# A change to a kernel

A Trainium2 kernel in Tile for eight cores. Each change is traced through the code before it is run; then its result is given, and at the end why.

## The inputs

From the reference program:

~~~python
D_MODEL = 1024
BATCH = 1
SEQ = 1024
DEPTH = 1
HEAD_DIM = 64
BLOCK = 128
RMS_EPS = 1e-6
SUBLN_EPS = 1e-5
A_HEADS = 4
A_QK = A_HEADS * 2 * HEAD_DIM
A_WIDTH = A_HEADS * 2 * HEAD_DIM
B_HEADS = 8
B_KV_HEADS = 2
B_GROUP = B_HEADS // B_KV_HEADS
B_WIDTH = B_HEADS * HEAD_DIM
B_KV = B_KV_HEADS * HEAD_DIM
WINDOW = 128
C_HEADS = 8
C_WIDTH = C_HEADS * HEAD_DIM
N_BRANCH = 3
SPLITS = (A_QK, A_QK, A_WIDTH, A_WIDTH,
          B_WIDTH, B_KV, B_KV, B_WIDTH,
          C_WIDTH, C_WIDTH, C_WIDTH, C_HEADS, C_WIDTH,
          N_BRANCH * D_MODEL)
D_IN = sum(SPLITS)
kernel_name = "hybrid_diff_swa_fox_gated_block"
_drawn_inputs = setup_float32
def setup_float32(seed: int = 0) -> dict:
    key = jax.random.key(0)
    ks = jax.random.split(key, 16)
    f32 = jnp.float32
    nrm = lambda k, shape: jax.random.normal(k, shape, dtype=f32)
    return {
        "x": nrm(ks[0], (BATCH, SEQ, D_MODEL)),
        "norm_gain": 1.0 + 0.05 * nrm(ks[1], (DEPTH, D_MODEL)),
        "w_in": nrm(ks[2], (DEPTH, D_MODEL, D_IN)) * D_MODEL ** -0.5,
        "b_forget": 0.1 * nrm(ks[3], (DEPTH, C_HEADS)),
        "lambda_q1": 0.1 * nrm(ks[4], (DEPTH, HEAD_DIM)),
        "lambda_k1": 0.1 * nrm(ks[5], (DEPTH, HEAD_DIM)),
        "lambda_q2": 0.1 * nrm(ks[6], (DEPTH, HEAD_DIM)),
        "lambda_k2": 0.1 * nrm(ks[7], (DEPTH, HEAD_DIM)),
        "subln_gain": 1.0 + 0.05 * nrm(ks[8], (DEPTH, 2 * HEAD_DIM)),
        "sinks": 0.5 * nrm(ks[9], (DEPTH, B_HEADS)),
        "w_up_a": nrm(ks[10], (DEPTH, A_WIDTH, D_MODEL)) * A_WIDTH ** -0.5,
        "w_up_b": nrm(ks[11], (DEPTH, B_WIDTH, D_MODEL)) * B_WIDTH ** -0.5,
        "w_up_c": nrm(ks[12], (DEPTH, C_WIDTH, D_MODEL)) * C_WIDTH ** -0.5,
        "w_o": nrm(ks[13], (DEPTH, D_MODEL, D_MODEL)) * D_MODEL ** -0.5,
        "final_gain": 1.0 + 0.05 * nrm(ks[14], (D_MODEL,)),
    }
def setup_float32(seed=0):
    import zlib
    import numpy as np
    out = dict(_drawn_inputs(seed))
    spreads = {}
    factors = {'b_forget': 5.764,
     'lambda_k1': 7.219,
     'lambda_q2': 7.594,
     'lambda_k2': 2.919,
     'subln_gain': 4.479,
     'sinks': 8.0}
    for name, (base, spread) in spreads.items():
        noise = np.random.default_rng([zlib.crc32(name.encode()), seed]).standard_normal(out[name].shape)
        drawn = base * np.exp(spread * noise) if base else spread * noise
        out[name] = __import__('jax').numpy.asarray(drawn.astype(out[name].dtype))
    for name, factor in factors.items():
        out[name] = (out[name] * factor).astype(out[name].dtype)
    return out
def setup_inputs():
    return {k: jnp.asarray(v).astype(jnp.bfloat16) for k, v in setup_float32(0).items()}
~~~

## The kernel

This version passes the check below.

~~~python
import numpy as np
import ml_dtypes
import concourse.bass as bass
import concourse.tile as tile
from concourse import libnrt, mybir
BF = mybir.dt.bfloat16
F32 = mybir.dt.float32
ALU = mybir.AluOpType
ACT = mybir.ActivationFunctionType
AX = mybir.AxisListType
GROUPS = [list(range(8))]
NEG = -1.0e30
O_QA, O_KA, O_VA, O_GA = 0, 512, 1024, 1536
O_QB, O_KB, O_VB, O_GB = 2048, 2560, 2688, 2816
O_QC, O_KC, O_VC, O_FC, O_GC, O_GM = 3328, 3840, 4352, 4864, 4872, 5384
def input_shard_spec():
    return {"x": (None, ("core_a", "core_b", "hbm"), None)}
def _tables():
    p = np.arange(128)[:, None]
    f = np.arange(128)[None, :]
    rel = np.arange(1024)[None, :] - 896.0
    rel = np.where(rel > p, NEG, rel)
    big = rel.astype(np.float32)
    masks = np.concatenate([np.where(f > p, NEG, 0.0), p <= f], axis=1)
    j = np.arange(256)[None, :]
    dist = p - j + 128
    tb = np.where((dist >= 0) & (dist < 128), -dist, NEG)
    tb0 = tb.copy()
    tb0[:, :128] = NEG
    tabb = np.stack([tb0] + [tb] * 7)
    slope = np.array([[2.0 ** (-2.0 * (r // 2 + 1))] for r in range(8)], np.float32)
    bf = ml_dtypes.bfloat16
    return big, masks.astype(bf), tabb.astype(bf), slope, np.eye(128).astype(bf)
def kernel(tc, ins, outs):
    nc = tc.nc
    big_np, masks_np, tabb_np, slope_np, ident_np = _tables()
    big_d = nc.inline_tensor(big_np, name="c_big")
    masks_d = nc.inline_tensor(masks_np, name="c_masks")
    tabb_d = nc.inline_tensor(tabb_np, name="c_tabb")
    slope_d = nc.inline_tensor(slope_np, name="c_slope")
    ident_d = nc.inline_tensor(ident_np, name="c_ident")
    out = outs[0]
    w_in = ins["w_in"][0].rearrange("(c p) n -> p c n", p=128)
    pid_s = nc.sync.partition_id()
    with (
        tc.sbuf_pool(name="const", bufs=1) as cp,
        tc.sbuf_pool(name="work", bufs=2) as wp,
        tc.psum_pool(name="ps", bufs=1) as pp,
        nc.allow_non_contiguous_dma(reason="column slices"),
        nc.allow_low_precision(reason="bf16 operands"),
    ):
        V, S, G, T = nc.vector, nc.scalar, nc.gpsimd, nc.tensor
        def ct(shape, dt, name, tag=None):
            return cp.tile(shape, dt, name=name, tag=tag or name)
        def after(ins, *others, sync=True):
            cls = mybir.DependencyClass.Sync if sync else mybir.DependencyClass.NoSync
            for o in others:
                tc.add_manual_dep(ins.ins, o.ins.name, mybir.DependencyInfo(cls, mybir.DependencyReason.DATA))
            return ins
        def chain(prev, ins):
            if prev is not None:
                after(ins, prev, sync=False)
            return ins
        x_sb = ct([128, 1024], BF, "x_sb")
        nc.sync.dma_start(out=x_sb[:], in_=ins["x"][0])
        gain = ct([128, 1024], BF, "gain")
        nc.sync.dma_start(out=gain[:], in_=ins["norm_gain"][0].partition_broadcast(128))
        ident = ct([128, 128], BF, "ident")
        nc.gpsimd.dma_start(out=ident[:], in_=ident_d[:, :])
        wv = ct([128, 8, 129], BF, "wv")
        for k, off in enumerate((O_VA, O_VC)):
            nc.sync.dma_start(out=wv[:, :, k * 64:(k + 1) * 64], in_=w_in[:, :, bass.ds(pid_s * 64 + off, 64)])
        nc.sync.dma_start(out=wv[:, :, 128:129], in_=w_in[:, :, bass.ds(pid_s + O_FC, 1)])
        bfor = ct([128, 1], BF, "bfor")
        nc.sync.dma_start(out=bfor[:], in_=ins["b_forget"][0:1, bass.ds(pid_s, 1)].partition_broadcast(128))
        wqk = ct([128, 8, 256], BF, "wqk")
        nc.sync.dma_start(out=wqk[:, :, 0:64], in_=w_in[:, :, bass.ds(pid_s * 64 + O_KA, 64)])
        warm = ct([128, 512], BF, "warm")
        V.memset(warm[:], 0.0)
        ones = ct([128, 128], F32, "ones")
        G.memset(ones[:], 1.0)
        vs = ct([128, 3, 8, 64], BF, "vs")
        mhalf = ct([128, 4], F32, "mhalf")
        G.memset(mhalf[:], -0.5)
        def warmup(count):
            for _ in range(count):
                psw = pp.tile([128, 512], F32, name="sa", tag="sa", bufs=2)
                T.matmul(psw[:], lhsT=warm[:, 0:128], rhs=warm[:], start=True, stop=True)
        warmup(8)
        junk = wp.tile([128, 1024], BF, name="junk", tag="junk", bufs=1)
        ss = ct([128, 2], F32, "ss")
        S.activation(junk[:, 0:512], x_sb[:, 0:512], ACT.Square, accum_out=ss[:, 0:1])
        V.tensor_tensor_reduce(junk[:, 512:1024], x_sb[:, 512:1024], x_sb[:, 512:1024], 1.0, 1024e-6, ALU.mult, ALU.add, ss[:, 1:2])
        ms = ct([128, 1], F32, "ms")
        msl = V.tensor_tensor(ms[:], ss[:, 0:1], ss[:, 1:2], ALU.add)
        xg = wp.tile([128, 1024], BF, name="xg", tag="jk2")
        after(V.tensor_tensor(xg[:], x_sb[:], gain[:], ALU.mult), msl, sync=False)
        rstd = ct([128, 1], F32, "rstd")
        G.tensor_tensor(rstd[:], ms[:], mhalf[:, 0:1], ALU.pow)
        xn = wp.tile([128, 1024], BF, name="xn", tag="jk2")
        for k in range(2):
            V.tensor_scalar(xn[:, k * 512:k * 512 + 512], xg[:, k * 512:k * 512 + 512], rstd[:], 32.0, ALU.mult, ALU.mult)
        ht = ct([128, 8, 128], BF, "ht")
        htf = ht[:].rearrange("p c s -> p (c s)")
        for k, nm in enumerate(("pst", "po", "mm", "mm")):
            pst = pp.tile([128, 256], BF, name=nm, tag=nm, bufs=2 if nm == "mm" else 1)
            for c in range(2):
                T.transpose(pst[:, c * 128:(c + 1) * 128], xn[:, (k * 2 + c) * 128:(k * 2 + c + 1) * 128], ident[:])
            (S.copy if k % 2 else V.tensor_copy)(htf[:, k * 256:k * 256 + 256], pst[:])
        warmup(8)
        hta_t = ct([128, 4, 8, 2, 128], BF, "hta", tag="hta")
        hta = [hta_t[:, k] for k in range(4)]
        hold = ct([128, 1], F32, "hold")
        with tc.collective(replica_groups=GROUPS, shared_outs=[h[:] for h in hta], sems=4) as cc:
            incs = []
            for k in range(4):
                incs.append(cc.remote_dma_broadcast_einops(
                    hta[k][:].rearrange("p r c s -> p r (c s)"), htf[:, k * 256:(k + 1) * 256],
                    remote_sem=cc.sems[k], repeat="R p f -> S p R f"))
            held = tc.keep_in_program_order(G.memset(hold[:], 0.0))
            for k in range(4):
                cc.wait_inc(cc.sems[k], incs[k], acquire=[hta[k][:]])
        def load(dst, src):
            return after(nc.sync.dma_start(out=dst, in_=src), held)
        def hx(sb, c):
            return hta[c // 2][:, sb, c % 2, :]
        for k, off in ((1, O_KC), (2, O_QA), (3, O_QC)):
            load(wqk[:, :, k * 64:(k + 1) * 64], w_in[:, :, bass.ds(pid_s * 64 + off, 64)])
        slope = ct([128, 1], F32, "slope")
        load(slope[:], slope_d[bass.ds(pid_s, 1), :].partition_broadcast(128))
        rel = ct([128, 1024], F32, "rel")
        load(rel[:], big_d[:, :])
        masks = ct([128, 256], BF, "masks")
        load(masks[:], masks_d[:, :])
        maskq, triub = masks[:, 0:128], masks[:, 128:256]
        tabb = ct([128, 256], BF, "tabb")
        load(tabb[:], tabb_d[bass.ds(pid_s, 1), :, :].rearrange("o p n -> (o p) n"))
        sink = ct([128, 8], BF, "sink")
        load(sink[:], ins["sinks"][0].partition_broadcast(128))
        htp = ct([128, 4, 256], BF, "htp")
        for k in range(4):
            nc.sync.dma_start(out=htp[:, k, :], in_=hta[k][:].rearrange("p r c s -> p r (c s)")[:, bass.ds((pid_s + 7) % 8, 1), :].rearrange("p o f -> p (o f)"))
        wkvb = ct([128, 8, 256], BF, "wkvb")
        load(wkvb[:], w_in[:, :, O_KB:O_KB + 256])
        wqb = ct([128, 8, 512], BF, "wqb")
        load(wqb[:], w_in[:, :, O_QB:O_QB + 512])
        wg = ct([128, 8, 576], BF, "wg")
        for k, off in enumerate((O_GA, O_GB, O_GC)):
            load(wg[:, :, 384 + k * 64:448 + k * 64], w_in[:, :, bass.ds(pid_s * 64 + off, 64)])
        for b in (2, 1, 0):
            load(wg[:, :, b * 128:(b + 1) * 128], w_in[:, :, bass.ds(pid_s * 128 + O_GM + b * 1024, 128)])
        wup = {}
        for nm in ("b", "c", "a"):
            wup[nm] = ct([128, 4, 1024], BF, "wup_" + nm)
            load(wup[nm][:], ins["w_up_" + nm][0].rearrange("(c p) n -> p c n", p=128))
        wo = ct([128, 8, 1024], BF, "wo")
        for half in range(2):
            load(wo[:, half * 4:half * 4 + 4, :], ins["w_o"][0].rearrange("(c p) n -> p c n", p=128)[:, half * 4:half * 4 + 4, :])
        lam4 = ct([128, 4, 64], BF, "lam4")
        for k, nm in enumerate(("lambda_q1", "lambda_k1", "lambda_q2", "lambda_k2")):
            load(lam4[:, k, :], ins[nm][0].partition_broadcast(128))
        subg = ct([128, 128], BF, "subg")
        load(subg[:], ins["subln_gain"][0].partition_broadcast(128))
        fgain = ct([128, 1024], BF, "fgain", tag="gain")
        load(fgain[:], ins["final_gain"][:].partition_broadcast(128))
        def mm_tile():
            return pp.tile([128, 512], F32, name="mm", tag="mm", bufs=2)
        fz = ct([128, 8], F32, "fz")
        def sc_tile(nm):
            return pp.tile([128, 512], F32, name=nm, tag=nm, bufs=2)
        psv = [sc_tile(nm)[:].rearrange("p (b n) -> p b n", b=2) for nm in ("sa", "sa", "sc", "sc")]
        for kh in range(4):
            for sb in range(8):
                for c in range(2):
                    T.matmul(psv[sb // 2][:, sb % 2, 0:129], lhsT=hta[kh][:, sb, c, :], rhs=wv[:, kh * 2 + c, :],
                             start=kh == 0 and c == 0 and sb % 2 == 0, stop=kh == 3 and c == 1 and sb % 2 == 1)
        for g in range(4):
            V.tensor_scalar(fz[:, g * 2:g * 2 + 2], psv[g][:, :, 128], bfor[:], None, ALU.add)
            S.copy(vs[:, 0:2, g * 2:g * 2 + 2, :].rearrange("p s b d -> p b s d"),
                   psv[g][:, :, 0:128].rearrange("p b (s d) -> p b s d", s=2))
        with tc.collective(replica_groups=GROUPS, shared_outs=[vs[:, 2]], sems=1, stream="pair") as cc:
            for arm in tc.SwitchCoreId([mybir.EngineType.Pool]):
                peer = libnrt.logical_to_physical_core_id(arm.logical ^ 1, arm.node_id_4)
                sib = libnrt.CoreAddress.from_physical(peer)
                mask = libnrt.get_dma_mask_from_physical(arm.pa.phys, peer)
                cc.remote_dma(vs[:, 2], vs[:, 0], remote_sem=cc.sems[0], pid=sib.pnc, routing_id=sib.rid, dma_engine_mask=mask)
            cc.wait_inc(cc.sems[0], mask.bit_count(), acquire=[vs[:, 2]])
        qT = ct([128, 1024], BF, "qT")
        kT = ct([128, 1024], BF, "kT")
        kts = []
        def qk(half):
            for w, dst in ((0, kT), (128, qT)):
                ps = mm_tile()
                for c in range(8):
                    T.matmul(ps[:].rearrange("p (a b) -> p a b", a=4), lhsT=wqk[:, c, w:w + 128],
                             rhs=hta[c // 2][:, half * 4:half * 4 + 4, c % 2, :], start=c == 0, stop=c == 7)
                if w:
                    S.mul(dst[:, half * 512:half * 512 + 512], ps[:], 0.125)
                else:
                    kts.append(V.tensor_copy(dst[:, half * 512:half * 512 + 512], ps[:]))
        accm = ct([128, 2, 8], F32, "accm")
        rsum = ct([128, 2, 8], F32, "rsum")
        snd = ct([128, 8, 192], BF, "snd")
        mxl = []
        probs = {}
        def scores(i):
            n = (i + 1) * 128
            sr = [wp.tile([128, 1024], F32, name="sr", tag="sr", bufs=3) for _ in range(2)]
            for lo in range(0, n, 512):
                hi = min(n, lo + 512)
                w, last = hi - lo, hi == n
                psa, psc = sc_tile("sa"), sc_tile("sc")
                prev = None
                for ps, r in ((psc, 64), (psa, 0)):
                    prev = chain(prev, T.matmul(ps[:, 0:w], lhsT=qT[r:r + 64, i * 128:(i + 1) * 128], rhs=kT[r:r + 64, lo:hi], start=True, stop=not (last and r)))
                if last:
                    chain(prev, T.matmul(psc[:, w - 128:w], lhsT=ident[:], rhs=maskq, start=False, stop=True))
                for h, ps, bias in ((0, psa, biasa[:, 1024 - n + lo:1024 - n + hi]), (1, psc, cneg[:, lo:hi])):
                    acc = accm[:, h, i:i + 1]
                    mxl.append(V.tensor_tensor_reduce(sr[h][:, lo:hi], ps[:, 0:w], bias, -1.0, acc if lo else 3.0e38, ALU.add, ALU.min, acc))
            for h in range(2):
                pr = wp.tile([128, 1024], BF, name="pr", tag="pr", bufs=3)
                S.activation(pr[:, 0:n], sr[h][:, 0:n], ACT.Exp, bias=accm[:, h, i:i + 1], scale=-1.0, accum_out=rsum[:, h, i:i + 1])
                probs[i, h] = pr
        def attend(i):
            n = (i + 1) * 128
            po = pp.tile([128, 3, 64], F32, name="po", tag="po")
            for h, slots in ((0, ((0, 0), (1, 2))), (1, ((2, 1),))):
                pst = pp.tile([128, 1024], BF, name="pst", tag="pst")
                for j in range(i + 1):
                    T.transpose(pst[:, j * 128:(j + 1) * 128], probs[i, h][:, j * 128:(j + 1) * 128], ident[:])
                pt = wp.tile([128, 1024], BF, name="pt", tag="pt", bufs=3)
                V.tensor_copy(pt[:, 0:n], pst[:, 0:n])
                for k, slot in slots:
                    for j in range(i + 1):
                        T.matmul(po[:, k, :], lhsT=pt[:, j * 128:(j + 1) * 128], rhs=vs[:, slot, j, :], start=j == 0, stop=j == i)
            rc = wp.tile([128, 2], F32, name="rc", tag="rc")
            V.reciprocal(rc[:], rsum[:, :, i])
            V.tensor_scalar(snd[:, i, 0:128].rearrange("p (s d) -> p s d", s=2), po[:, 0:2, :], rc[:, 0:1], None, ALU.mult)
            V.tensor_scalar(snd[:, i, 128:192], po[:, 2, :], rc[:, 1:2], None, ALU.mult)
        gs1 = ct([128, 8, 192], BF, "gs1")
        gs2 = ct([128, 8, 384], BF, "gs2")
        def gab(k):
            ps = pp.tile([128, 2, 192], F32, name="mm", tag="mm", bufs=2)
            for sb in range(2):
                for c in range(8):
                    T.matmul(ps[:, sb, :], lhsT=hx(k * 2 + sb, c), rhs=wg[:, c, 384:576], start=c == 0, stop=c == 7)
            tg = wp.tile([128, 2, 192], BF, name="tg", tag="tg")
            S.activation(tg[:], ps[:], ACT.Tanh, scale=0.5)
            V.scalar_tensor_tensor(gs1[:, k * 2:k * 2 + 2, :], tg[:], 1.0, ps[:], ALU.add, ALU.mult)
        def gm(b, half):
            ps = mm_tile()
            for c in range(8):
                T.matmul(ps[:].rearrange("p (a b) -> p a b", a=4), lhsT=wg[:, c, b * 128:(b + 1) * 128],
                         rhs=hta[c // 2][:, half * 4:half * 4 + 4, c % 2, :], start=c == 0, stop=c == 7)
            S.activation(gs2[:, half * 4:half * 4 + 4, b * 128:(b + 1) * 128],
                         ps[:].rearrange("p (a b) -> p a b", a=4), ACT.Tanh, scale=0.5)
        def proj_bq():
            ps = mm_tile()
            for t in range(4):
                for c in range(8):
                    T.matmul(ps[:, t * 128:(t + 1) * 128], lhsT=wqb[:, c, t * 128:(t + 1) * 128], rhs=ht[:, c, :], start=c == 0, stop=c == 7)
            S.mul(qbT[:].rearrange("p t s -> p (t s)"), ps[:], 0.125)
        def proj_bkv():
            ps = mm_tile()
            for blk, src in ((0, htp[:].rearrange("p k (c s) -> p (k c) s", c=2)), (1, ht[:])):
                for c in range(8):
                    T.matmul(ps[:, blk * 128:(blk + 1) * 128], lhsT=wkvb[:, c, 0:128], rhs=src[:, c, :], start=c == 0, stop=c == 7)
                for c in range(8):
                    T.matmul(ps[:, 256 + blk * 128:256 + (blk + 1) * 128], lhsT=src[:, c, :], rhs=wkvb[:, c, 128:256], start=c == 0, stop=c == 7)
            for kv in range(2):
                for dup in range(2):
                    S.copy(kbT[dup * 64:dup * 64 + 64, kv, :], ps[kv * 64:kv * 64 + 64, 0:256])
            S.copy(vb[:].rearrange("p b k -> p (b k)"), ps[:, 256:512])
        def attend_b(yb_ps, hh):
            pst = pp.tile([128, 1024], BF, name="pst", tag="pst")
            for k in range(8):
                h, blk = hh * 4 + k // 2, k % 2
                T.transpose(pst[:, k * 128:(k + 1) * 128], pb[:, h, blk * 128:(blk + 1) * 128], ident[:])
            ptb = wp.tile([128, 1024], BF, name="pt", tag="pt", bufs=3)
            S.copy(ptb[:], pst[:])
            for k in range(8):
                h, blk = hh * 4 + k // 2, k % 2
                T.matmul(yb_ps[:, h * 64:(h + 1) * 64], lhsT=ptb[:, k * 128:(k + 1) * 128],
                         rhs=vb[:, blk, hh * 64:(hh + 1) * 64], start=blk == 0, stop=blk == 1)
        qbT = ct([128, 4, 128], BF, "qbT")
        kbT = ct([128, 2, 256], BF, "kbT")
        vb = ct([128, 2, 128], BF, "vb")
        qk(0)
        nab = ct([128, 8], F32, "nab")
        V.scalar_tensor_tensor(nab[:], fz[:], -1.0, fz[:], ALU.mult, ALU.min)
        ea = ct([128, 8], F32, "ea")
        S.activation(ea[:], nab[:], ACT.Exp)
        la = ct([128, 8], F32, "la")
        S.activation(la[:], ea[:], ACT.Ln, bias=1.0)
        nlogf = ct([128, 8], F32, "nlogf")
        mz = ct([128, 8], F32, "mz")
        V.tensor_scalar(mz[:], fz[:], 0.0, None, ALU.min)
        after(V.tensor_tensor(nlogf[:], la[:], mz[:], ALU.subtract), kts[0], sync=False)
        lhi = ct([128, 8], BF, "lhi")
        V.tensor_copy(lhi[:], nlogf[:])
        llo = ct([128, 8], BF, "llo")
        V.tensor_tensor(llo[:], nlogf[:], lhi[:], ALU.subtract)
        incl = ct([128, 8], F32, "incl")
        V.tensor_tensor_scan(incl[:], ones[:, 0:8], nlogf[:], 0.0, ALU.mult, ALU.add)
        excl = ct([128, 8], F32, "excl")
        V.tensor_tensor(excl[:], incl[:], nlogf[:], ALU.subtract)
        pse = pp.tile([128, 8], F32, name="po", tag="po")
        T.matmul(pse[:], lhsT=ones[:], rhs=excl[:], start=True, stop=True)
        offc = ct([128, 8], F32, "offc")
        V.tensor_copy(offc[:], pse[:])
        cneg = ct([128, 1024], F32, "cneg")
        for half in range(2):
            ps = sc_tile("sa")
            for b in range(4):
                blk = half * 4 + b
                for k, part in enumerate((lhi, llo)):
                    T.matmul(ps[:, b * 128:(b + 1) * 128], lhsT=part[:, blk:blk + 1].to_broadcast([128, 128]),
                             rhs=triub, start=k == 0, stop=k == 1)
            V.tensor_tensor(cneg[:, half * 512:half * 512 + 512].rearrange("p (b k) -> p b k", b=4),
                            ps[:].rearrange("p (b k) -> p b k", b=4),
                            offc[:, half * 4:half * 4 + 4].unsqueeze(2).to_broadcast([128, 4, 128]), ALU.add)
        biasa = rel
        G.tensor_scalar(rel[:], rel[:], slope[:], None, ALU.mult)
        x4 = ct([128, 1024], BF, "x4")
        after(G.tensor_scalar(x4[:], x_sb[:], 4.0, None, ALU.mult), held, sync=False)
        for i in range(4):
            scores(i)
        qk(1)
        for i in range(4):
            attend(i)
        nsink = ct([128, 8], F32, "nsink")
        G.tensor_scalar(nsink[:], sink[:], -1.0, None, ALU.mult)
        negb = ct([128, 8], F32, "negb")
        rsb = ct([128, 8], F32, "rsb")
        pb = ct([128, 8, 256], BF, "pb")
        biasb = ct([128, 8, 256], BF, "biasb")
        for h in range(8):
            G.tensor_scalar(biasb[:, h, :], tabb[:], 2.0 ** (-(h + 1)), None, ALU.mult)
        def scores_b(t2):
            pl = sc_tile("sa")
            ph = sc_tile("sc")
            for k in range(2):
                t = t2 * 2 + k
                T.matmul(pl[:, k * 256:(k + 1) * 256], lhsT=qbT[0:64, t, :], rhs=kbT[0:64, t2, :], start=True, stop=True)
                T.matmul(ph[:, k * 256:(k + 1) * 256], lhsT=qbT[64:128, t, :], rhs=kbT[64:128, t2, :], start=True, stop=True)
            for k in range(2):
                for base, src in ((0, pl), (1, ph)):
                    h = (t2 * 2 + k) * 2 + base
                    tb = wp.tile([128, 256], F32, name="tb", tag="tb", bufs=2)
                    V.tensor_tensor_reduce(tb[:], src[:, k * 256:(k + 1) * 256], biasb[:, h, :], -1.0, nsink[:, h:h + 1],
                                           ALU.add, ALU.min, negb[:, h:h + 1])
                    S.activation(pb[:, h, :], tb[:], ACT.Exp, bias=negb[:, h:h + 1], scale=-1.0, accum_out=rsb[:, h:h + 1])
        scores(7)
        proj_bq()
        scores(6)
        proj_bkv()
        attend(7)
        gab(0)
        scores_b(0)
        gab(1)
        scores(5)
        attend(6)
        gab(2)
        scores_b(1)
        gab(3)
        scores(4)
        attend(5)
        gm(2, 0)
        attend(4)
        gm(2, 1)
        esk = ct([128, 8], F32, "esk")
        V.tensor_tensor(esk[:], sink[:], negb[:], ALU.add)
        S.activation(esk[:], esk[:], ACT.Exp)
        rb = ct([128, 8], F32, "rb")
        V.tensor_tensor(rb[:], rsb[:], esk[:], ALU.add)
        V.reciprocal(rb[:], rb[:])
        yb_ps = pp.tile([128, 512], F32, name="yb_ps", tag="po")
        attend_b(yb_ps, 0)
        gm(1, 0)
        attend_b(yb_ps, 1)
        ybn = ct([128, 8, 64], BF, "ybn")
        V.tensor_tensor(ybn[:], yb_ps[:].rearrange("p (h d) -> p h d", h=8),
                        rb[:].unsqueeze(2).to_broadcast([128, 8, 64]), ALU.mult)
        gm(1, 1)
        for half in range(2):
            gm(0, half)
        lj = ct([128, 64], F32, "lj")
        ld = ct([128, 2], F32, "ld")
        after(V.tensor_tensor_reduce(lj[:], lam4[:, 0, :], lam4[:, 1, :], 1.0, 0.0, ALU.mult, ALU.add, ld[:, 0:1]), mxl[-1], sync=False)
        V.tensor_tensor_reduce(lj[:], lam4[:, 2, :], lam4[:, 3, :], 1.0, 0.0, ALU.mult, ALU.add, ld[:, 1:2])
        le = ct([128, 2], F32, "le")
        S.activation(le[:], ld[:], ACT.Exp)
        nlam = ct([128, 1], F32, "nlam")
        V.tensor_tensor(nlam[:], le[:, 1:2], le[:, 0:1], ALU.subtract)
        V.tensor_scalar(nlam[:], nlam[:], -0.2, None, ALU.add)
        after(V.tensor_scalar(fgain[:], fgain[:], 8.0, None, ALU.mult), mxl[-1], sync=False)
        sub8 = ct([128, 128], F32, "sub8")
        after(V.tensor_scalar(sub8[:], subg[:], 0.8 * 128.0 ** 0.5, None, ALU.mult), mxl[-1], sync=False)
        def exchange(dst, src):
            with tc.collective(replica_groups=GROUPS, shared_outs=[dst[:]], sems=1) as cc:
                inc = cc.remote_dma_broadcast_einops(dst[:], src[:], remote_sem=cc.sems[0], rearrange="R p S f -> S p R f")
                cc.wait_inc(cc.sems[0], inc, acquire=[dst[:]])
        gr1 = ct([128, 8, 192], BF, "gr1")
        gr2 = ct([128, 8, 384], BF, "gr2")
        rcv = ct([128, 8, 192], BF, "rcv")
        exchange(gr1, gs1)
        exchange(rcv, snd)
        yb = ct([128, 512], BF, "yb")
        V.tensor_tensor(yb[:].rearrange("p (h d) -> p h d", h=8), ybn[:], gr1[:, :, 64:128], ALU.mult)
        sgA = ct([128, 4, 128], BF, "sgA")
        V.tensor_tensor(sgA[:].rearrange("p h (m f) -> p h m f", m=2),
                        gr1[:, :, 0:64].rearrange("p (h m) f -> p h m f", m=2),
                        sub8[:].rearrange("p (m f) -> p m f", m=2).unsqueeze(1).to_broadcast([128, 4, 2, 64]), ALU.mult)
        comb = ct([128, 4, 128], BF, "comb")
        rv = rcv[:, :, 0:128].rearrange("p (h m) f -> p h m f", m=2)
        for k in range(2):
            V.scalar_tensor_tensor(comb[:, :, k * 64:k * 64 + 64], rv[:, :, 1, 64 - k * 64:128 - k * 64], nlam[:],
                                   rv[:, :, 0, k * 64:k * 64 + 64], ALU.mult, ALU.add)
        sq = ct([128, 4, 128], BF, "sq")
        ms4 = ct([128, 4], F32, "ms4")
        for h in range(4):
            V.tensor_tensor_reduce(sq[:, h, :], comb[:, h, :], comb[:, h, :], 1.0, 128e-5, ALU.mult, ALU.add, ms4[:, h:h + 1])
        rs4 = ct([128, 4], F32, "rs4")
        G.tensor_tensor(rs4[:], ms4[:], mhalf[:], ALU.pow)
        exchange(gr2, gs2)
        def flip(nm, y, tag):
            pst = pp.tile([128, 512], BF, name=tag, tag=tag, bufs=2 if tag in ("sa", "sc") else 1)
            for c in range(4):
                T.transpose(pst[:, c * 128:(c + 1) * 128], y[:, c * 128:(c + 1) * 128], ident[:])
            yT = ct([128, 512], BF, "yT" + nm)
            S.copy(yT[:], pst[:])
            return yT
        def up(nm, yT, halves, half):
            for dc in range(4):
                d = (half * 4 + dc) * 128
                for c in range(4):
                    T.matmul(halves[half][:, dc * 128:(dc + 1) * 128], lhsT=wup[nm][:, c, d:d + 128],
                             rhs=yT[:, c * 128:(c + 1) * 128], start=c == 0, stop=c == 3)
        def gate(dst, u, half, b):
            hs = slice(half * 4, half * 4 + 4)
            V.scalar_tensor_tensor(dst[:, hs, :], gr2[:, hs, b * 128:(b + 1) * 128], 1.0,
                                   u[half].rearrange("p (a b) -> p a b", a=4), ALU.add, ALU.mult)
        yc = ct([128, 512], BF, "yc")
        V.tensor_tensor(yc[:].rearrange("p (h d) -> p h d", h=8), rcv[:, :, 128:192], gr1[:, :, 128:192], ALU.mult)
        ya = ct([128, 512], BF, "ya")
        for h in range(4):
            V.scalar_tensor_tensor(ya[:, h * 128:(h + 1) * 128], comb[:, h, :], rs4[:, h:h + 1], sgA[:, h, :], ALU.mult, ALU.mult)
        yTb = flip("b", yb, "po")
        yTc = flip("c", yc, "pst")
        yTa = flip("a", ya, "sc")
        ub = [mm_tile()[:] for _ in range(2)]
        uc = [sc_tile("sa")[:] for _ in range(2)]
        ua = [sc_tile("sc")[:] for _ in range(2)]
        mrg = {nm: ct([128, 8, 128], BF, "mrg" + nm) for nm in "abc"}
        mT = ct([128, 8, 128], BF, "mT", tag="kT")
        for half in range(2):
            up("b", yTb, ub, half)
            gate(mrg["b"], ub, half, 1)
        for half in range(2):
            hs = slice(half * 4, half * 4 + 4)
            up("c", yTc, uc, half)
            gate(mrg["c"], uc, half, 2)
            V.tensor_tensor(mrg["b"][:, hs, :], mrg["b"][:, hs, :], mrg["c"][:, hs, :], ALU.add)
            up("a", yTa, ua, half)
            gate(mrg["a"], ua, half, 0)
            V.tensor_tensor(mT[:, hs, :], mrg["a"][:, hs, :], mrg["b"][:, hs, :], ALU.add)
        og = wp.tile([128, 1024], F32, name="og", tag="ogt", bufs=1)
        oss = ct([128, 2], F32, "oss")
        pso = [mm_tile() for _ in range(2)]
        for half in range(2):
            T.matmul(pso[half][:], lhsT=ident[:], rhs=x4[:, half * 512:(half + 1) * 512], start=True, stop=False)
        for ch in range(2):
            for half in range(2):
                for c in range(ch * 4, ch * 4 + 4):
                    T.matmul(pso[half][:], lhsT=mT[:, c, :], rhs=wo[:, c, half * 512:(half + 1) * 512],
                             start=False, stop=c == 7)
        for half in range(2):
            hs = slice(half * 512, half * 512 + 512)
            S.activation(junk[:, hs], pso[half][:], ACT.Square, scale=0.25, accum_out=oss[:, half:half + 1])
            if half:
                oms = ct([128, 1], F32, "oms")
                omsl = V.scalar_tensor_tensor(oms[:], oss[:, 0:1], 1024e-6, oss[:, 1:2], ALU.add, ALU.add)
            ogl = V.tensor_tensor(og[:, hs], pso[half][:], fgain[:, hs], ALU.mult)
        after(ogl, omsl, sync=False)
        orstd = ct([128, 1], F32, "orstd")
        G.tensor_tensor(orstd[:], oms[:], mhalf[:, 0:1], ALU.pow)
        fin = ct([128, 1024], BF, "fin", tag="qT")
        for k in range(4):
            q = slice(k * 256, (k + 1) * 256)
            if k % 2:
                S.mul(fin[:, q], og[:, q], orstd[:])
            else:
                V.tensor_scalar(fin[:, q], og[:, q], orstd[:], None, ALU.mult)
        every = ct([128, 4, 8, 256], BF, "every", tag="hta")
        parts = ((0, 64, 0), (64, 128, 0), (0, 128, 1), (0, 128, 2), (0, 128, 3))
        with tc.collective(replica_groups=GROUPS, shared_outs=[every[:]], sems=len(parts)) as cc:
            for arm in tc.SwitchCoreId([mybir.EngineType.Pool]):
                rank = arm.logical % 8
                base = arm.logical - rank
                routes = []
                for r in range(8):
                    phys = libnrt.logical_to_physical_core_id(base + r, arm.node_id_4)
                    routes.append((phys, libnrt.CoreAddress.from_physical(phys)))
                p0, root = routes[0]
                for sem, (lo, hi, k) in zip(cc.sems, parts):
                    cc.remote_dma(every[lo:hi, k, rank, :], fin[lo:hi, k * 256:(k + 1) * 256], remote_sem=sem, pid=root.pnc,
                                  routing_id=root.rid, dma_engine_mask=libnrt.get_dma_mask_from_physical(routes[rank][0], p0))
                if rank == 0:
                    total = sum(libnrt.get_dma_mask_from_physical(p, p0).bit_count() for p, _ in routes)
                    for sem, (lo, hi, k) in zip(cc.sems, parts):
                        cc.wait_inc(sem, total, acquire=[every[lo:hi, k]])
        with tc.If(pid_s == 0):
            for lo, hi, k in parts:
                nc.sync.dma_start(out=out[0].rearrange("(r p) f -> p r f", p=128)[lo:hi, :, k * 256:(k + 1) * 256], in_=every[lo:hi, k])
~~~

## The check

Each version is built for the chip and then run in the instruction-level simulator with its race detector on. The run must end, and the outputs must be finite and agree with the reference within bounds. A version can fail by a data race, a semaphore race, a deadlock, NaN or inf, wrong values, a read of memory that it has not written, or a refusal by the build. The simulator fills memory that was never written with NaN and refuses most reads of bytes that still belong to an earlier tile. Tile gives a tile its slot at its first write; tiles of one tag take their slots in the order in which the code first writes them, while other ready work may be reordered; a deadlock over slots is found when the kernel is built.

## Change 1, to the kernel above

~~~diff
--- before.py
+++ after.py
@@ -82,32 +82,33 @@
         vs = ct([128, 3, 8, 64], BF, "vs")
         mhalf = ct([128, 4], F32, "mhalf")
         G.memset(mhalf[:], -0.5)
-        def warmup(count):
+        def warmup(count, prev=None):
             for _ in range(count):
                 psw = pp.tile([128, 512], F32, name="sa", tag="sa", bufs=2)
-                T.matmul(psw[:], lhsT=warm[:, 0:128], rhs=warm[:], start=True, stop=True)
-        warmup(8)
+                prev = chain(prev, T.matmul(psw[:], lhsT=warm[:, 0:128], rhs=warm[:], start=True, stop=True))
+            return prev
+        warmed = warmup(8)
         junk = wp.tile([128, 1024], BF, name="junk", tag="junk", bufs=1)
         ss = ct([128, 2], F32, "ss")
         S.activation(junk[:, 0:512], x_sb[:, 0:512], ACT.Square, accum_out=ss[:, 0:1])
-        V.tensor_tensor_reduce(junk[:, 512:1024], x_sb[:, 512:1024], x_sb[:, 512:1024], 1.0, 1024e-6, ALU.mult, ALU.add, ss[:, 1:2])
-        ms = ct([128, 1], F32, "ms")
-        msl = V.tensor_tensor(ms[:], ss[:, 0:1], ss[:, 1:2], ALU.add)
-        xg = wp.tile([128, 1024], BF, name="xg", tag="jk2")
-        after(V.tensor_tensor(xg[:], x_sb[:], gain[:], ALU.mult), msl, sync=False)
+        V.tensor_tensor_reduce(junk[:, 512:1024], x_sb[:, 512:1024], x_sb[:, 512:1024], 1.0 / 1024.0, 1e-6, ALU.mult, ALU.add, ss[:, 1:2])
         rstd = ct([128, 1], F32, "rstd")
-        G.tensor_tensor(rstd[:], ms[:], mhalf[:, 0:1], ALU.pow)
-        xn = wp.tile([128, 1024], BF, name="xn", tag="jk2")
-        for k in range(2):
-            V.tensor_scalar(xn[:, k * 512:k * 512 + 512], xg[:, k * 512:k * 512 + 512], rstd[:], 32.0, ALU.mult, ALU.mult)
+        S.activation(rstd[:], ss[:, 0:1], ACT.Sqrt, bias=ss[:, 1:2], scale=1.0 / 1024.0)
+        V.reciprocal(rstd[:], rstd[:])
+        xn = wp.tile([128, 1024], BF, name="xn", tag="jk2", bufs=1)
+        for k in range(4):
+            q = slice(k * 256, k * 256 + 256)
+            V.scalar_tensor_tensor(xn[:, q], x_sb[:, q], rstd[:], gain[:, q], ALU.mult, ALU.mult)
         ht = ct([128, 8, 128], BF, "ht")
         htf = ht[:].rearrange("p c s -> p (c s)")
         for k, nm in enumerate(("pst", "po", "mm", "mm")):
             pst = pp.tile([128, 256], BF, name=nm, tag=nm, bufs=2 if nm == "mm" else 1)
             for c in range(2):
-                T.transpose(pst[:, c * 128:(c + 1) * 128], xn[:, (k * 2 + c) * 128:(k * 2 + c + 1) * 128], ident[:])
-            (S.copy if k % 2 else V.tensor_copy)(htf[:, k * 256:k * 256 + 256], pst[:])
-        warmup(8)
+                warmed = chain(warmed, T.transpose(pst[:, c * 128:(c + 1) * 128], xn[:, (k * 2 + c) * 128:(k * 2 + c + 1) * 128], ident[:]))
+            evac = (S.copy if k % 2 else V.tensor_copy)(htf[:, k * 256:k * 256 + 256], pst[:])
+        warmup(8, warmed)
+        pre = ct([128, 1], F32, "pre")
+        after(S.activation(pre[:], warm[:, 0:1], ACT.Exp), evac, sync=False)
         hta_t = ct([128, 4, 8, 2, 128], BF, "hta", tag="hta")
         hta = [hta_t[:, k] for k in range(4)]
         hold = ct([128, 1], F32, "hold")
@@ -137,9 +138,6 @@
         load(tabb[:], tabb_d[bass.ds(pid_s, 1), :, :].rearrange("o p n -> (o p) n"))
         sink = ct([128, 8], BF, "sink")
         load(sink[:], ins["sinks"][0].partition_broadcast(128))
-        htp = ct([128, 4, 256], BF, "htp")
-        for k in range(4):
-            nc.sync.dma_start(out=htp[:, k, :], in_=hta[k][:].rearrange("p r c s -> p r (c s)")[:, bass.ds((pid_s + 7) % 8, 1), :].rearrange("p o f -> p (o f)"))
         wkvb = ct([128, 8, 256], BF, "wkvb")
         load(wkvb[:], w_in[:, :, O_KB:O_KB + 256])
         wqb = ct([128, 8, 512], BF, "wqb")
@@ -260,18 +258,27 @@
             for t in range(4):
                 for c in range(8):
                     T.matmul(ps[:, t * 128:(t + 1) * 128], lhsT=wqb[:, c, t * 128:(t + 1) * 128], rhs=ht[:, c, :], start=c == 0, stop=c == 7)
-            S.mul(qbT[:].rearrange("p t s -> p (t s)"), ps[:], 0.125)
+            qv = qbT[:].rearrange("p (e o) s -> p e o s", o=2)
+            for g in range(2):
+                for o in range(2):
+                    S.mul(qv[g * 64:g * 64 + 64, :, o, :],
+                          ps[o * 64:o * 64 + 64, g * 256:g * 256 + 256].rearrange("p (e s) -> p e s", e=2), 0.125)
         def proj_bkv():
-            ps = mm_tile()
-            for blk, src in ((0, htp[:].rearrange("p k (c s) -> p (k c) s", c=2)), (1, ht[:])):
-                for c in range(8):
-                    T.matmul(ps[:, blk * 128:(blk + 1) * 128], lhsT=wkvb[:, c, 0:128], rhs=src[:, c, :], start=c == 0, stop=c == 7)
-                for c in range(8):
-                    T.matmul(ps[:, 256 + blk * 128:256 + (blk + 1) * 128], lhsT=src[:, c, :], rhs=wkvb[:, c, 128:256], start=c == 0, stop=c == 7)
-            for kv in range(2):
-                for dup in range(2):
-                    S.copy(kbT[dup * 64:dup * 64 + 64, kv, :], ps[kv * 64:kv * 64 + 64, 0:256])
-            S.copy(vb[:].rearrange("p b k -> p (b k)"), ps[:, 256:512])
+            ps = pp.tile([128, 2, 128], F32, name="mm", tag="mm", bufs=2)
+            for c in range(8):
+                T.matmul(ps[:, 0, :], lhsT=wkvb[:, c, 0:128], rhs=ht[:, c, :], start=c == 0, stop=c == 7)
+            for c in range(8):
+                T.matmul(ps[:, 1, :], lhsT=ht[:, c, :], rhs=wkvb[:, c, 128:256], start=c == 0, stop=c == 7)
+            S.copy(kvb[:, 1], ps[:].rearrange("p t k -> p (t k)"))
+            with tc.collective(replica_groups=GROUPS, shared_outs=[kvb[:, 0]], sems=1, stream="next") as cc:
+                for arm in tc.SwitchCoreId([mybir.EngineType.Pool]):
+                    rank = arm.logical % 8
+                    peer = libnrt.logical_to_physical_core_id(arm.logical - rank + (rank + 1) % 8, arm.node_id_4)
+                    nxt = libnrt.CoreAddress.from_physical(peer)
+                    mask = libnrt.get_dma_mask_from_physical(arm.pa.phys, peer)
+                    cc.remote_dma(kvb[:, 0], kvb[:, 1], remote_sem=cc.sems[0], pid=nxt.pnc, routing_id=nxt.rid, dma_engine_mask=mask)
+                    prev = libnrt.logical_to_physical_core_id(arm.logical - rank + (rank + 7) % 8, arm.node_id_4)
+                    cc.wait_inc(cc.sems[0], libnrt.get_dma_mask_from_physical(prev, arm.pa.phys).bit_count(), acquire=[kvb[:, 0]])
         def attend_b(yb_ps, hh):
             pst = pp.tile([128, 1024], BF, name="pst", tag="pst")
             for k in range(8):
@@ -282,10 +289,9 @@
             for k in range(8):
                 h, blk = hh * 4 + k // 2, k % 2
                 T.matmul(yb_ps[:, h * 64:(h + 1) * 64], lhsT=ptb[:, k * 128:(k + 1) * 128],
-                         rhs=vb[:, blk, hh * 64:(hh + 1) * 64], start=blk == 0, stop=blk == 1)
+                         rhs=kvb[:, blk, 128 + hh * 64:192 + hh * 64], start=blk == 0, stop=blk == 1)
         qbT = ct([128, 4, 128], BF, "qbT")
-        kbT = ct([128, 2, 256], BF, "kbT")
-        vb = ct([128, 2, 128], BF, "vb")
+        kvb = ct([128, 2, 256], BF, "kvb")
         qk(0)
         nab = ct([128, 8], F32, "nab")
         V.scalar_tensor_tensor(nab[:], fz[:], -1.0, fz[:], ALU.mult, ALU.min)
@@ -342,19 +348,19 @@
             ph = sc_tile("sc")
             for k in range(2):
                 t = t2 * 2 + k
-                T.matmul(pl[:, k * 256:(k + 1) * 256], lhsT=qbT[0:64, t, :], rhs=kbT[0:64, t2, :], start=True, stop=True)
-                T.matmul(ph[:, k * 256:(k + 1) * 256], lhsT=qbT[64:128, t, :], rhs=kbT[64:128, t2, :], start=True, stop=True)
+                T.matmul(pl[:, k * 256:(k + 1) * 256], lhsT=qbT[0:64, t, :], rhs=kvb[0:64, :, 0:128], start=True, stop=True)
+                T.matmul(ph[:, k * 256:(k + 1) * 256], lhsT=qbT[64:128, t, :], rhs=kvb[64:128, :, 0:128], start=True, stop=True)
             for k in range(2):
                 for base, src in ((0, pl), (1, ph)):
-                    h = (t2 * 2 + k) * 2 + base
+                    h = t2 * 2 + k + 4 * base
                     tb = wp.tile([128, 256], F32, name="tb", tag="tb", bufs=2)
                     V.tensor_tensor_reduce(tb[:], src[:, k * 256:(k + 1) * 256], biasb[:, h, :], -1.0, nsink[:, h:h + 1],
                                            ALU.add, ALU.min, negb[:, h:h + 1])
                     S.activation(pb[:, h, :], tb[:], ACT.Exp, bias=negb[:, h:h + 1], scale=-1.0, accum_out=rsb[:, h:h + 1])
         scores(7)
+        proj_bkv()
+        scores(6)
         proj_bq()
-        scores(6)
-        proj_bkv()
         attend(7)
         gab(0)
         scores_b(0)
@@ -394,7 +400,7 @@
         nlam = ct([128, 1], F32, "nlam")
         V.tensor_tensor(nlam[:], le[:, 1:2], le[:, 0:1], ALU.subtract)
         V.tensor_scalar(nlam[:], nlam[:], -0.2, None, ALU.add)
-        after(V.tensor_scalar(fgain[:], fgain[:], 8.0, None, ALU.mult), mxl[-1], sync=False)
+        after(V.tensor_scalar(fgain[:], fgain[:], 0.25, None, ALU.mult), mxl[-1], sync=False)
         sub8 = ct([128, 128], F32, "sub8")
         after(V.tensor_scalar(sub8[:], subg[:], 0.8 * 128.0 ** 0.5, None, ALU.mult), mxl[-1], sync=False)
         def exchange(dst, src):
@@ -424,12 +430,13 @@
         rs4 = ct([128, 4], F32, "rs4")
         G.tensor_tensor(rs4[:], ms4[:], mhalf[:], ALU.pow)
         exchange(gr2, gs2)
+        flipped = []
         def flip(nm, y, tag):
             pst = pp.tile([128, 512], BF, name=tag, tag=tag, bufs=2 if tag in ("sa", "sc") else 1)
             for c in range(4):
                 T.transpose(pst[:, c * 128:(c + 1) * 128], y[:, c * 128:(c + 1) * 128], ident[:])
             yT = ct([128, 512], BF, "yT" + nm)
-            S.copy(yT[:], pst[:])
+            flipped.append(S.copy(yT[:], pst[:]))
             return yT
         def up(nm, yT, halves, half):
             for dc in range(4):
@@ -449,6 +456,7 @@
         yTb = flip("b", yb, "po")
         yTc = flip("c", yc, "pst")
         yTa = flip("a", ya, "sc")
+        after(S.activation(pre[:], ones[:, 0:1], ACT.Sqrt), flipped[-1], sync=False)
         ub = [mm_tile()[:] for _ in range(2)]
         uc = [sc_tile("sa")[:] for _ in range(2)]
         ua = [sc_tile("sc")[:] for _ in range(2)]
@@ -462,6 +470,8 @@
             up("c", yTc, uc, half)
             gate(mrg["c"], uc, half, 2)
             V.tensor_tensor(mrg["b"][:, hs, :], mrg["b"][:, hs, :], mrg["c"][:, hs, :], ALU.add)
+        for half in range(2):
+            hs = slice(half * 4, half * 4 + 4)
             up("a", yTa, ua, half)
             gate(mrg["a"], ua, half, 0)
             V.tensor_tensor(mT[:, hs, :], mrg["a"][:, hs, :], mrg["b"][:, hs, :], ALU.add)
@@ -479,12 +489,13 @@
             hs = slice(half * 512, half * 512 + 512)
             S.activation(junk[:, hs], pso[half][:], ACT.Square, scale=0.25, accum_out=oss[:, half:half + 1])
             if half:
+                orstd = ct([128, 1], F32, "orstd")
+                S.activation(orstd[:], oss[:, 1:2], ACT.Sqrt, bias=oms[:], scale=1.0 / 1024.0)
+            ogl = V.tensor_tensor(og[:, hs], pso[half][:], fgain[:, hs], ALU.mult)
+            if not half:
                 oms = ct([128, 1], F32, "oms")
-                omsl = V.scalar_tensor_tensor(oms[:], oss[:, 0:1], 1024e-6, oss[:, 1:2], ALU.add, ALU.add)
-            ogl = V.tensor_tensor(og[:, hs], pso[half][:], fgain[:, hs], ALU.mult)
-        after(ogl, omsl, sync=False)
-        orstd = ct([128, 1], F32, "orstd")
-        G.tensor_tensor(orstd[:], oms[:], mhalf[:, 0:1], ALU.pow)
+                V.tensor_scalar(oms[:], oss[:, 0:1], 1.0 / 1024.0, 1e-6, ALU.mult, ALU.add)
+        V.reciprocal(orstd[:], orstd[:])
         fin = ct([128, 1024], BF, "fin", tag="qT")
         for k in range(4):
             q = slice(k * 256, (k + 1) * 256)
~~~

### Trace

1. Hunks in order.
 - `warmup` takes and returns a chain of NoSync edges on TensorE. Tag "sa".
 - RMS norm: `ms`, `xg` and the Pool `pow` go. `ss[:, 1:2]` becomes a mean plus eps, `rstd` is a ScalarE Sqrt then a VectorE reciprocal, and `xn` is written in four quarters. Tag "jk2" drops to one buffer.
 - The transposes join the chain. `evac` is named. `pre` (new, [128,1]) receives an Exp.
 - `htp` and its four DMAs are removed.
 - `proj_bq` permutes heads into `qbT`. `proj_bkv` computes only its own block into `kvb[:, 1]` and sends it to the next core on stream "next" with one semaphore. `kbT` and `vb` go.
 - `attend_b` and `scores_b` read `kvb`; `h` is renumbered; `proj_bkv` moves between `scores(7)` and `scores(6)`.
 - `fgain` factor 8.0 becomes 0.25. `flipped` is collected and a Sqrt into `pre` added. The "a" up-projection gets its own loop. The final norm uses Sqrt and reciprocal.

2. Warmup chain: can the edges form a cycle? Eight matmuls into "sa" come first, then eight transposes into "pst", "po", "mm", "mm", then eight more "sa" matmuls. Each edge goes from an earlier line to a later one, and all are TensorE instructions. The psw tiles are never read, so their slots free on completion, and no edge waits on a later slot. The second warmup's first matmul follows the last transpose, which needs `xn`; `xn` needs nothing from that warmup. No cycle.

3. First norm, by numbers. In `scores`, the call with scale -1.0 and ops add, min must yield `-(ps + bias)`, because Exp is then applied with `scale=-1.0`; the scale therefore acts on the op0 result and the init joins op1. So `ss[:, 1:2]` = sum(x² of the second half)/1024 + 1e-6. The activation gives sqrt(ss0/1024 + ss1), matching `func(scale * in + bias)` in the Trainium skill's ScalarE page. The reciprocal gives 1/rms. Before, the factor 32 = sqrt(1024) compensated for a sum; now a mean is used and 32 is gone. `xn` = x·rstd·gain, quarters 0:256, 256:512, 512:768, 768:1024, covers the tile. Transpose k reads columns k·256 onward. Values agree. That page lists Sqrt with a loose budget, but measures at most 58 ULP on [1,2), small beside bf16.

4. "jk2" with one buffer: who else uses it? Only `xn` remains, written once. `junk` has its own tag. No slot wait arises.

5. `pre`: are both ends of each NoSync edge on the same engine? `evac` at k = 3 is `S.copy`, and `flipped[-1]` is the `S.copy` of `yTa`; both new activations are on ScalarE. Inputs are `warm[:, 0:1]` and `ones[:, 0:1]`, both memset earlier. Nothing reads `pre`. The two writes to it are tracked by Tile. Closed.

6. Removing `htp`: are waits lost? Its DMAs read `hta` only and fed only the old `proj_bkv`. The replacement must supply the previous core's K and V. The `hta` slot reuse by `every` now has fewer readers to wait for. SBUF shrinks: 2 KiB, 1 KiB and 512 B go, `kvb` costs 1 KiB.

7. `proj_bq` indices. `ps[o*64.., t]` holds head 2t + o. `qv` splits the index of `qbT` as 2e + o; the write at (g, e, o) takes t = 2g + e, so head 4g + 2e + o. Thus `qbT[0:64, t]` is head t and `qbT[64:128, t]` is head 4 + t. First trip g=0, o=0: heads 0, 2 to t = 0, 2. Middle g=0, o=1: heads 1, 3, with input at partition 64 and output at 0. Last g=1, o=1: heads 5, 7 to t = 1, 3. All 4×128 columns on both halves are written. ScalarE reads PSUM at 0 or 64 and writes SBUF at 0 or 64, with 64 partitions on both sides.

8. `scores_b`: t = t2·2 + k, and `h = t2 * 2 + k + 4 * base`. t2=0,k=0 gives heads 0, 4; t2=1,k=1 gives 3, 7. This matches step 7. Heads 0-3 use KV head 0, which is rows 0:64 of K transposed; heads 4-7 use rows 64:128. Both operands start at the same partition. `kvb[0:64, :, 0:128]` walks block 0 (previous) then block 1 (own), 256 keys, the order `tabb` expects. `pb[:, h]`, `rsb`, `negb` and `biasb` all use true h, so `attend_b` stays aligned. After both calls, all eight heads are filled.

9. The rhs there has free dims (2, 128), while the output is a flat 256-column slice. Is that legal? The element count is 256 on both sides and the traversal order is the same. Elsewhere `qk` and `gm` reshape the output to the rhs dims. Whether the builder demands equal rank is not shown by the printed lines, and the Trainium skill does not say. The machine meaning is right; some refusal risk remains.

10. `proj_bkv` PSUM. `ps` is [128, 2, 128] F32, 1 KiB, one bank. Group 0 finishes at c = 7 before group 1's `start`. The skill's PSUM page says a first matmul clears bits over the bank, not data, so group 0's finished sums survive. Column 0:128 of the copy is K transposed, 128:256 is V with tokens on partitions, matching `rhs=kvb[:, blk, 128 + hh * 64:192 + hh * 64]`.

11. Ring exchange. Rank 0 sends to 1 and waits for 7; rank 3 sends to 4, waits for 2; rank 7 sends to 0, waits for 6. Sender mask is `get_dma_mask_from_physical(arm.pa.phys, peer)`; the receiver counts the bits for `(prev, arm.pa.phys)`, the same pair (source, destination). So the count awaited equals what arrives, even if masks differ by distance; that explains the wait sitting inside the arm. One sender per semaphore, one semaphore per receiver: can another increment meet it? Of the DMAs in this collective, only rank-1's targets this core's `cc.sems[0]`. The send precedes the wait in each arm, so the ring does not stall on itself.

12. Who writes `kvb[:, 0]` before its read? The remote DMA, with `acquire=[kvb[:, 0]]` ordering the matmuls in `scores_b` and `attend_b`. Source `kvb[:, 1]` is written by `S.copy` before the send and never rewritten. Both halves belong to one tile with its own tag, so no earlier tile's readers are in the way. Core 0 receives core 7's finite block, and `tb0[:, :128] = NEG` masks it.

13. Does Pool waiting in the arm block something the send needs? The send needs `ht`, `wkvb`, an "mm" slot and ScalarE. The "mm" holders before it are the `qk` tiles, evacuated by ScalarE and VectorE. `biasa` on Pool precedes `scores(7)` in code and needs only loads. `biasb` comes before it too. No cycle is seen.

14. Tail. At half 0, `oms` = oss0/1024 + 1e-6 is created; at half 1, `orstd` = sqrt(oss1/1024 + oms), so `oms` exists by then. Square uses 0.25·pso, and `og` = pso·fgain·0.25, so og·orstd is right; formerly 8 = 32·0.25. `ogl` being unused is harmless. In the up loops, "mm", "sa" and "sc" hold two tiles each; `pso` takes "mm" after `ub` is gated, and `ua` takes "sc" after `yTa` is copied. `mrg["b"]` is complete for both halves before the "a" loop reads it.

15. Weighing: norms, head order, sums and slots all close. The riskiest new access is the read of `kvb[:, 0]`, closed by the per-arm `cc.wait_inc(...)` with the matching source-destination mask and its `acquire`. The residue is the rank mismatch of step 9 and the wait inside the arms. The forecast is a pass.

Verdict before the run: it passes the check (chance of passing: 77 in 100).

### Result

The version passed the check.

## Why change 1 passed

A near version failed with a semaphore race:

~~~text
concourse.bass_interp.WorkerRaceCondition: Worker process crashed during simulation: 2 (exit code 1), 4 (exit code 1), 8 (exit code 1)
Worker 2 raised bass_rust.SemaphoreRace: PE (I-5803) waits for semaphore $106 collective_5_88 >= 8, which can be met part-way through core 0 (I-1139) (incremented it to 16): on hardware the wait may pass before all of it has landed.
(The other workers' errors are in this exception's `raised`, and on stderr.)
~~~

From that version to this one:

~~~diff
--- before.py
+++ after.py
@@ -278,5 +278,6 @@
                     mask = libnrt.get_dma_mask_from_physical(arm.pa.phys, peer)
                     cc.remote_dma(kvb[:, 0], kvb[:, 1], remote_sem=cc.sems[0], pid=nxt.pnc, routing_id=nxt.rid, dma_engine_mask=mask)
-                cc.wait_inc(cc.sems[0], mask.bit_count(), acquire=[kvb[:, 0]])
+                    prev = libnrt.logical_to_physical_core_id(arm.logical - rank + (rank + 7) % 8, arm.node_id_4)
+                    cc.wait_inc(cc.sems[0], libnrt.get_dma_mask_from_physical(prev, arm.pa.phys).bit_count(), acquire=[kvb[:, 0]])
         def attend_b(yb_ps, hh):
             pst = pp.tile([128, 1024], BF, name="pst", tag="pst")
~~~

The place most easily broken is the count announced for `kvb[:, 0]`. Each core sends to the next rank but receives from the previous one, so the width of its own send does not give its incoming count. The near version called `cc.wait_inc(cc.sems[0], mask.bit_count(), acquire=[kvb[:, 0]])` after the loop. There `mask` is the Python value left by the last arm, so one number served every core.

The message shows the outcome: PE waits for >= 8 on a semaphore that core 0's instruction raises to 16, so the wait can be met part-way. PE's read is likely a `kvb` matmul in `scores_b`, which the message does not name.

The passing line computes `get_dma_mask_from_physical(prev, arm.pa.phys)` in each arm: the same source and destination with which the previous rank formed its send mask. By the tools' rule, a dependent after the join waits for the largest total over the arms, and the join pads the others. The matmuls that read `kvb[:, 0]` come after the join, so none can pass on half a transfer.

The deciding rule comes from the message, and the Trainium skill's DMA page agrees: an intermediate semaphore value does not tell which bytes have landed. The simulator pass does not settle the chip; there it is not run.

The trace in hindsight. Step 11 decided it by matching the sender's pair with the receiver's.

Its "count awaited equals what arrives" is false for cores below the largest total: readers after the join wait for the largest over the arms, padded by the join. Its "send precedes the wait in each arm" treats `cc.wait_inc` as a wait, but by default `cc.wait_inc` executes nothing. Step 13's "Pool waiting in the arm" does not come from the `cc.wait_inc` call either.

Step 13's "holders before it are the `qk` tiles" holds for the slot it reuses but leaves out the two transpose tiles that used "mm" earlier, both evacuated.

The pass settles step 9's doubt: the build accepted the (2, 128) rhs with a flat 256-column output. That step rested on unseen builder behaviour. Step 15's residue about the wait is gone too.

To carry over. When a symmetric exchange becomes a ring, check that each core announces the count of the route it receives on, computed in its own arm, and that no loop variable leaks out of the arms into `wait_inc`.
